# A change to a kernel

A Trainium2 kernel in Tile. Each change is traced through the code before it is run; then its result is given, and at the end why.

## The inputs

From the reference program:

~~~python
D_MODEL = 1024
BATCH = 1
SEQ = 256
DEPTH = 1
N_MEM = 256
NORM_EPS = 1e-6
NEG_INF = -1e30
MIX_WIDTH = D_MODEL
MOBA_WIDTH = MIX_WIDTH // 2
RET_WIDTH = MIX_WIDTH - MOBA_WIDTH
MOBA_HEAD_DIM = 64
MOBA_HEADS = MOBA_WIDTH // MOBA_HEAD_DIM
MOBA_BLOCK = 256
MOBA_TOPK = 3
MOBA_Q_BLOCK = 32
ROPE_THETA = 500000.0
ROPE_DIM = MOBA_HEAD_DIM // 4
RET_HEADS = 4
RET_V_DIM = RET_WIDTH // RET_HEADS
RET_QK_DIM = RET_V_DIM // 2
RET_CHUNK = 128
RET_THETA = 10000.0
CROSS_HEADS = 4
CROSS_HEAD_DIM = D_MODEL // CROSS_HEADS
D_FF = -(-8 * D_MODEL // (3 * 256)) * 256
W_MQ = MOBA_WIDTH
W_MK = MOBA_WIDTH
W_MV = MOBA_WIDTH
W_RQ = RET_HEADS * RET_QK_DIM
W_RK = RET_HEADS * RET_QK_DIM
W_RV = RET_WIDTH
W_RG = RET_WIDTH
IN_PROJ_WIDTH = W_MQ + W_MK + W_MV + W_RQ + W_RK + W_RV + W_RG
kernel_name = "hymba_moba_retnet_sandwich_layer"
_drawn_inputs = setup_inputs
def setup_inputs(seed: int = 0) -> dict:
    key = jax.random.key(seed)
    ks = jax.random.split(key, 16)
    def w(k, shape, fan_in):
        return jax.random.normal(k, shape, jnp.float32) * (fan_in ** -0.5)
    def gain(k):
        return 1.0 + 0.05 * jax.random.normal(k, (DEPTH, D_MODEL), jnp.float32)
    return {
        "x": jax.random.normal(ks[0], (BATCH, SEQ, D_MODEL), jnp.float32),
        "mem": jax.random.normal(ks[1], (BATCH, N_MEM, D_MODEL), jnp.float32),
        "g_pre_mix": gain(ks[2]),
        "w_in": w(ks[3], (DEPTH, D_MODEL, IN_PROJ_WIDTH), D_MODEL),
        "w_out": w(ks[4], (DEPTH, MIX_WIDTH, D_MODEL), MIX_WIDTH),
        "g_post_mix": gain(ks[5]),
        "g_pre_cross": gain(ks[6]),
        "g_mem": gain(ks[7]),
        "w_cq": w(ks[8], (DEPTH, D_MODEL, D_MODEL), D_MODEL),
        "w_ckv": w(ks[9], (DEPTH, D_MODEL, 2 * D_MODEL), D_MODEL),
        "w_co": w(ks[10], (DEPTH, D_MODEL, D_MODEL), D_MODEL),
        "g_post_cross": gain(ks[11]),
        "g_pre_ffn": gain(ks[12]),
        "w_gate_up": w(ks[13], (DEPTH, D_MODEL, 2 * D_FF), D_MODEL),
        "w_down": w(ks[14], (DEPTH, D_FF, D_MODEL), D_FF),
        "g_post_ffn": gain(ks[15]),
    }
def setup_inputs(seed=0):
    import zlib
    import numpy as np
    out = dict(_drawn_inputs(seed))
    spreads = {}
    factors = {}
    for name, (base, spread) in spreads.items():
        noise = np.random.default_rng([zlib.crc32(name.encode()), seed]).standard_normal(out[name].shape)
        drawn = base * np.exp(spread * noise) if base else spread * noise
        out[name] = __import__('jax').numpy.asarray(drawn.astype(out[name].dtype))
    for name, factor in factors.items():
        out[name] = (out[name] * factor).astype(out[name].dtype)
    return out
~~~

## The kernel

This version passes the check below. Parts that the changes do not touch are left out, as marked.

~~~python
from contextlib import ExitStack
import concourse.bass as bass
import concourse.tile as tile
from concourse import mybir
from concourse._compat import with_exitstack
F32 = mybir.dt.float32
F32R = mybir.dt.float32r
BF16 = mybir.dt.bfloat16
AF = mybir.ActivationFunctionType
ALU = mybir.AluOpType
AX = mybir.AxisListType
P = 128
D = 1024
EPS = 1e-6
MOBA_HEADS = 8
RET_HEADS = 4
CROSS_HEADS = 4
RING = 9
RAW = 6
FFN_Q = 64
HOMES = {0: ('hA', 'kT', None, None), 1: ('hB', 'qv', None, None), 2: ('hA', 'kT', 'ret', '21'),
         3: ('hB', 'qv', None, None), 4: ('hA', 'kT', 'ret', '12')}
SEVEN = tuple(HOMES)
ON_CHIP = (4, 3, 2, 1)
DMA_LOW = ()
HOME_LOADS = "late-pool"
USE = '0:1 0:2 1:1 1:2 r20 r21 0:5 0:6 0:3 0:7 0:4 1:5 d20 1:6 1:3 d21 1:7 d0 1:4 d1 2:1 d2 2:2 2:5 d3 2:6 2:3 d4 2:7 2:4 d5 3:1 d6 3:2 d7 3:5 d8 3:6 3:3 d9 3:7 d10 3:4 d11 4:1 d12 4:5 d13 4:2 4:6 d14 4:3 4:7 d15 4:4'.split()
SPLIT = '0:1 0:2 1:1 1:2 r20 0:5 r21 0:3 0:6 0:7 0:4 1:5 d20 1:3 1:6 d21 1:7 d0 1:4 d1 2:1 2:2 d2 2:5 2:3 d3 2:6 d4 2:7 d5 2:4 3:1 d6 3:2 d7 3:5 d8 3:3 3:6 d9 3:7 d10 3:4 d11 4:1 d12 4:2 4:5 d13 4:3 4:6 d14 4:7 d15 4:4'.split()
DOWN_END = (16, 17, 18, 19)
FIRST_OUT = (0, 512, 768, 1024)
LAST_OUT = (0, 768, 1024)
ROW_TILES = tuple(int(what[1:]) for what in USE if what[0] == "r")
ROWS_AT = FFN_Q
SEVEN_AT = ROWS_AT + 2 * len(ROW_TILES)
DOWN_AT = SEVEN_AT + 8 * len(SEVEN)
WAIT = {
    "cpb0": 2, "cpb1": 1, "cpv0": 7, "cpv1": 1, "cu0": 3, "cu1": 4, "ex_c0": 2, "ex_c1": 1, "ex_m00": 0,
    "ex_m10": 0, "ex_m11": 5, "f0_0": 8, "f0_1": 5, "g_add": 1, "g_silu": 5, "gate0": 3, "gate1": 6,
    "gp1": 5, "gp2": 0, "k_add": 0, "k_hl": 3, "lag": 2, "ret": 20, "low": 6, "mq": 0, "mb": 0, "mrow": 4, "ms": 21, "mst": 5,
    "nm_c0": 6, "nm_c1": 7, "nm_m00": 5, "nm_m10": 5, "nm_m11": 5, "pace": 58, "pv1": 2, "q_hl": 1, "ro0": 7,
    "ro1": 8, "rope_k0": 4, "rope_k1": 10, "rope_q0": 5, "rope_q1": 8, "rope_r0": 4, "rope_r1": 9, "rs": 0,
    "sc_c0": 0, "sc_c1": 0, "u0": 4, "u1": 3, "u2": 2, "u_add": 4, "u_mul": 4, "u_hl": 4, "xa_cross0": 0, "xa_cross1": 1,
    "xa_mix0": 8, "xa_mix1": 4, "near": 18, "now": 5, "sum": 3, "ts": 0, "ts0": 1, "ts1": 0, "s_silu": 4, "s_t0": 4, "s_mul": 1, "s_t1": 1, "xd": 4, "xh_cross0": 1, "xh_cross1": 1, "xh_mix0": 2, "xh_mix1": 2, "xn0": 2, "xn1": 2, "hold0": 1, "hold": 2, "hold_low": 3,
    "xs": 11, "fg0": 4, "fg1": 0, "xw_cross0": 4, "xw_cross1": 3, "xw_mix0": 4, "xw_mix1": 0,
}
WARM = 9
EARLY = 4
C_ID, C_MASK, C_MCOS, C_MSIN, C_RCOS, C_RSIN, C_DEC, C_END = 0, 128, 384, 416, 448, 576, 704, 1728
@with_exitstack
def tile_hybrid_layer(
    ctx: ExitStack,
    tc: tile.TileContext,
    gx: bass.AP,
# ... lines 54 to 60 left out
):
    nc = tc.nc
    ctx.enter_context(tc.manual_schedule())
    cpool = ctx.enter_context(tc.tile_pool(name="cpool", bufs=1))
    hlp = ctx.enter_context(tc.tile_pool(name="hlp", bufs=RING))
    rawp = ctx.enter_context(tc.tile_pool(name="rawp", bufs=RAW))
    stp = ctx.enter_context(tc.tile_pool(name="stp", bufs=1))
    t2k = ctx.enter_context(tc.tile_pool(name="t2k", bufs=7))
    p4 = ctx.enter_context(tc.tile_pool(name="p4", bufs=2))
    pt4 = ctx.enter_context(tc.tile_pool(name="pt4", bufs=3))
    actp = ctx.enter_context(tc.tile_pool(name="actp", bufs=1))
    sm = ctx.enter_context(tc.tile_pool(name="sm", bufs=12))
    psS = ctx.enter_context(tc.tile_pool(name="psS", bufs=1, space=bass.MemoryType.PSUM))
    psB = ctx.enter_context(tc.tile_pool(name="psB", bufs=3, space=bass.MemoryType.PSUM))
    psC = ctx.enter_context(tc.tile_pool(name="psC", bufs=1, space=bass.MemoryType.PSUM))
    def tok(t):
        return slice(t * P, (t + 1) * P)
    def tmp2k(name):
        return t2k.tile([P, 512], F32, tag="t2k", name=name)
    def small(name):
        return sm.tile([P, 8], F32, tag="sm", name=name)
    turn = [0]
    def accS(name, slot=None):
        if slot is None:
            slot = turn[0]
            turn[0] = (slot + 1) % 4
        return psS.tile([P, 512], F32, tag=f"S{slot}", name=name)
    def accB(name):
        return psB.tile([P, 512], F32, tag="B", name=name)
    def accC(name):
        return psC.tile([P, 4, P], F32, tag="C", name=name)
    cst = cpool.tile([P, C_DEC], F32, tag="cst", name="cst")
    gains = cpool.tile([P, 32], F32, tag="gains", name="gains")
    xg = t2k.tile([P, 512], F32, tag="t2k", name="xg")
    gp = gains.rearrange("p (g k) -> p g k", g=4)
    x_sb = cpool.tile([P, 2, D], F32, tag="x", name="x_sb")
    junk = cpool.tile([P, D], BF16, tag="junk", name="junk")
    mhalf = cpool.tile([P, 8], F32, tag="mhalf", name="mhalf")
# ... lines 99 to 103 left out
    T = {}
    rstd = {}
    emitted = set()
    def need(*keys):
        missing = [k for k in keys if k not in emitted]
        assert not missing, missing
    def st_tile(name, tag):
        T[f"{name}_k"] = stp.tile([P, 8, 512], F32R, tag=tag, name=name)
        T[name] = T[f"{name}_k"].rearrange("p k (s m) -> p s k m", s=2)
    raws, hls = {}, {}
    items = [("w", q) for q in range(FFN_Q)]
    queue = []
    sums = {}
    def load_home(engine, g, home, part, w):
        if part == 0:
            sums[(g, home)] = actp.tile([P, 2, D], F32, tag=home, name=f"sum_{home}{g}")
        engine.dma_start(sums[(g, home)][:, part, :], weights[w])
    def load_weight():
        if not queue:
            return
        q = queue.pop(0)
        kind, w = items[q][:2]
        if kind == "w":
            raws[q] = rawp.tile([P, D], F32, tag="raw", name=f"raw{q}")
            nc.sync.dma_start(raws[q], weights[w])
        else:
            for key in firsts[q]:
                if key[:2] not in follows:
                    load_home(nc.sync, *key)
            load_weight()
    homes = {}
    ringed = []
    split_at = {}
    keep = {}
    beside = {}
    firsts, follows, released = {}, {}, {}
    def free_home(q, i):
        if len(ringed) < RING or last_use[ringed[-RING]] + WAIT["lag"] <= i:
            return "hl"
        if q >= FFN_Q and ("oT", 7, 1) in emitted:
            for tag in ("qv", "kT", "ret", "hA", "hB"):
                if not keep[tag][0] - WAIT["ret"] < q <= keep[tag][1] and (tag not in homes or
                                                                           last_use[homes[tag]] + WAIT["lag"] <= i):
                    return tag
        return None
    def split_weight(q, parts=1, home="hl"):
        kind = items[q][0]
        dma_low = kind == "w" and items[q][1] - DOWN_AT in DMA_LOW
        if kind == "w":
            raw = raws.pop(q)
        else:
            g, tag, part = items[q][2:5]
            raw = sums[(g, tag)][:, part, :]
        if home == "hl":
            ringed.append(q)
            h = hlp.tile([P, 2, D], F32R, tag="hl", name=f"hl{q}")
        else:
            homes[home] = q
            h = actp.tile([P, 2, D], F32R, tag=home, name=f"hl{q}")
        w = D // parts
        for i in range(parts):
            n = slice(i * w, (i + 1) * w)
            nc.scalar.activation(h[:, 0, n], raw[:, n], AF.Copy)
            if dma_low:
                nc.scalar.activation(h[:, 1, n], h[:, 0, n].bitcast(F32), AF.Copy, scale=-1.0)
                nc.gpsimd.dma_start(h[:, 1, n], weights[items[q][1]], accum_op=ALU.add)
            else:
                nc.vector.tensor_tensor(out=h[:, 1, n], in0=raw[:, n], in1=h[:, 0, n].bitcast(F32), op=ALU.subtract)
        hls[q] = h
        split_at[q] = step_no[0]
        if kind != "w":
            plus, more = items[q][5:7]
            if plus is not None:
                nc.vector.tensor_tensor(out=raw, in0=raw, in1=sums[(g, plus)][:, part, :], op=ALU.add)
            if more is not None:
                nc.gpsimd.dma_start(raw, weights[more], accum_op=ALU.add)
            for key in released.get(q, ()):
                load_home(nc.gpsimd if HOME_LOADS == "late-pool" else nc.sync, *key)
        if kind == "w":
            load_weight()
    def inv_rms(key, ss0, ss1=None, n=1):
        v = small(f"v_{key}")
        if ss1 is None:
            nc.vector.tensor_scalar(v[:, :n], ss0, EPS, None, op0=ALU.add)
        else:
            nc.vector.tensor_scalar(v[:, :n], ss0, ss1, EPS, op0=ALU.add, op1=ALU.add)
        r = cpool.tile([P, 8], F32, tag=f"r_{key}", name=f"r_{key}")
        nc.gpsimd.tensor_tensor(out=r[:, :n], in0=v[:, :n], in1=mhalf[:, :n], op=ALU.pow)
        rstd[key] = r
        return r
    def mean_square(dst, src, n):
        nc.scalar.activation(junk[:, :n], src, AF.Square, scale=1.0 / 32.0, accum_out=dst)
    def gain_split(name, g, src, k):
        dst, cols = T[name], slice(0, 256)
        gain = (xg if name == "xT" else gains)[:, 8 * g + k:8 * g + k + 1]
        emitted.update(((name, k, 0), (name, k, 1)))
        nc.scalar.activation(dst[:, 0, k, cols], src, AF.Copy, scale=gain)
        nc.vector.scalar_tensor_tensor(dst[:, 1, k, cols], src, gain, dst[:, 0, k, cols].bitcast(F32), op0=ALU.mult,
                                       op1=ALU.subtract)
    def split4(name, k0, t, c, n=4):
        dst = T[name][:, 0] if name == "fT" else T[name]
        nc.scalar.activation(dst[:, 0, k0:k0 + n, tok(t)], c[:, :n, :], AF.Copy)
        nc.vector.tensor_tensor(out=dst[:, 1, k0:k0 + n, tok(t)], in0=c[:, :n, :],
                                in1=dst[:, 0, k0:k0 + n, tok(t)].bitcast(F32), op=ALU.subtract)
        emitted.update((name, k, t) for k in range(k0, k0 + n))
    def evac(dst, acc, r):
        nc.scalar.activation(dst, acc, AF.Copy, scale=r)
    def row_rms(key):
        T[f"R_{key}"] = cpool.tile([P, 256], F32, tag="R", name=f"R_{key}")
        c = accC(f"c_R_{key}")
        for t in range(2):
            nc.tensor.transpose(c[:, t, :], rstd[f"{key}{t}"][:, 0:1].to_broadcast([P, P]), ident)
        nc.scalar.activation(T[f"R_{key}"], c[:, 0:2, :].rearrange("p t k -> p (t k)"), AF.Copy)
    active = []
    step_no = [0]
    resumed = [0]
    def spawn(gen, wait=0):
        active.append([step_no[0] + wait, gen])
    def run_side():
        for item in list(active):
            while item[0] <= step_no[0]:
                resumed[0] += 1
                try:
                    item[0] = step_no[0] + next(item[1])
                except StopIteration:
                    active.remove(item)
                    break
    def moba_qk(kind, t, acc):
        nat = tmp2k(f"nat_{kind}{t}")
        evac(nat, acc, rstd[f"x{t}"][:, 0:1])
# ... lines 234 to 250 left out
    def softmax_unit(key, n, keys, scale, fill, row=None, finish=None, after=None):
# ... lines 252 to 258 left out
        p = p4.tile([P, D], F32, tag="p4", name=f"p_{key}")
# ... lines 260 to 279 left out
        if finish is None:
            pt = pt4.tile([P, 8, P], F32, tag="pt4", name=f"ptT_{key}")
# ... lines 282 to 293 left out
    def masked_banks(t, g):
        keys = P * (t + 1)
        mask = cst[:, C_MASK + 256 - keys:C_MASK + 256]
        T[f"s_m{t}{g}"] = [accS(f"s_m{t}{g}{e}", e) for e in range(2)]
        wide = mask[:, None, :].to_broadcast([P, 512 // keys, keys])
        one, two = [s.rearrange("p (h k) -> p h k", k=keys) for s in T[f"s_m{t}{g}"]]
        nc.scalar.activation(one, wide, AF.Copy)
        nc.vector.tensor_copy(two, wide)
        yield 0
    def moba_unit(t, g, after=None):
# ... lines 304 to 320 left out
    def moba_units():
        yield from moba_unit(0, 0, masked_banks(1, 0))
        yield WAIT["u1"]
        yield from moba_unit(1, 0, masked_banks(1, 1))
        yield WAIT["u2"]
        yield from moba_unit(1, 1)
# ... lines 327 to 399 left out
        on = tmp2k(f"on{t}")
# ... lines 401 to 405 left out
    def ret_gate(t, acc):
        sg = tmp2k(f"rsg{t}")
        nc.scalar.activation(sg, acc, AF.Silu, scale=rstd[f"x{t}"][:, 0:1])
        on = T[f"ron{t}"]
        nc.vector.tensor_tensor(out=on, in0=on, in1=sg, op=ALU.mult)
        yield WAIT[f"gate{t}"]
        c = accC(f"c_ro{t}")
        for j in range(4):
            nc.tensor.transpose(c[:, j, :], on[:, j * P:(j + 1) * P], ident)
        split4("mixT", 4, t, c)
    posts = {}
    def load_gpost(i, wait=0):
        if wait:
            yield wait
        g = cpool.tile([P, D], F32, tag="gpost", name=f"gpost{i}")
        nc.sync.dma_start(g, gpost[i:i + 1, :].to_broadcast([P, D]))
        T["gpost"] = g
        yield 0
    def post_half(stage, t, half, acc):
        key = f"{stage}{t}"
        if key not in posts:
            posts[key] = (small(f"ss_{key}"), [None, None])
        ss, cg = posts[key]
        mean_square(ss[:, half:half + 1], acc, 512)
        cg[half] = tmp2k(f"cg_{key}{half}")
        nc.vector.tensor_tensor(out=cg[half], in0=acc, in1=T["gpost"][:, half * 512:(half + 1) * 512], op=ALU.mult)
    def post_add(stage, t):
        ss, cg = posts.pop(f"{stage}{t}")
        r = inv_rms(f"p_{stage}{t}", ss[:, 0:1], ss[:, 1:2])
        for half in range(2):
            xs = x_sb[:, t, half * 512:(half + 1) * 512]
            nc.vector.scalar_tensor_tensor(xs, cg[half], r[:, 0:1], xs, op0=ALU.mult, op1=ALU.add)
    def post_and_pre(stage, t, g, dst_name, key):
# ... lines 439 to 444 left out
        dst = T[dst_name]
        src = x_sb[:, t, :]
        if stage == "cross":
            src = p4.tile([P, D], F32, tag="p4", name=f"xn{t}")
# ... lines 449 to 465 left out
        if stage == "cross" and t == 1 and SEVEN:
            spawn(token_sums(), WAIT["ts"])
    def tri(dst, a, b, start, stop):
        nc.tensor.matmul(dst, a[0], b[0], start=start, stop=False, skip_group_check=True)
        nc.tensor.matmul(dst, a[0], b[1], start=False, stop=False, skip_group_check=True)
        nc.tensor.matmul(dst, a[1], b[0], start=False, stop=stop, skip_group_check=True)
    def hi_lo(hi, lo, src):
        nc.scalar.activation(hi, src, AF.Copy)
        nc.vector.tensor_tensor(out=lo, in0=src, in1=hi.bitcast(F32), op=ALU.subtract)
    def half_tiles(name):
        return [pt4.tile([P, 4, 256], F32R, tag="pt4", name=f"{name}{i}") for i in range(2)]
    def cross_unit(t):
        def fill(s):
            qh, ql, kh, kl = T["cqh"], T["cql"], T["ckh"], T["ckl"]
            for h in range(4):
                for kk in range(2):
                    k = 2 * h + kk
                    tri(s[h // 2][:, (h % 2) * 256:(h % 2 + 1) * 256],
                        (qh[:, k, tok(t)], ql[k // 4][:, k % 4, tok(t)]), (kh[:, k, :], kl[:, k, :]), kk == 0, kk == 1)
                if h == 1:
                    yield WAIT[f"sc_c{t}"]
            emitted.add(f"cs{t}")
        def finish(b, src):
            if "pth" not in T:
                need("cs0", "cs1")
                T["pth"] = actp.tile([P, 8, 256], F32R, tag="ret", name="pth")
                T["ptl"] = half_tiles("ptl")
            hi_lo(T["pth"][:, 4 * b:4 * b + 4, tok(t)], T["ptl"][b][:, :, tok(t)], src)
            emitted.add(f"pc{t}{b}")
# ... lines 495 to 510 left out
    def ffn_gate_T(i, acc):
        buf = tmp2k(f"sg{i}")
        T[f"sg{i}"] = buf
        sg = buf[:, 0:256]
        nc.scalar.activation(sg, acc[:, 256:512], AF.Copy)
        yield WAIT["g_add"]
        nc.vector.tensor_tensor(out=sg, in0=acc[:, 0:256], in1=sg, op=ALU.add)
        yield WAIT["g_silu"]
        nc.scalar.activation(sg, sg, AF.Silu)
        emitted.add(f"sg{i}")
    def ffn_up_T(i, acc):
# ... lines 522 to 530 left out
        if i == 20:
            T["f5"] = p4.tile([P, 2, 2, 256], F32R, tag="p4", name="f5")
        dst = T["f5"] if i >= 20 else T["fT"][:, (i // 4) % 2]
# ... lines 534 to 537 left out
    def token_sums():
        T["comb"] = [(pt4 if i < 3 else p4).tile([P, 2, 4, P], F32R, tag="pt4" if i < 3 else "p4", name=f"comb{i}")
                     for i in range(4)]
        for i in range(4):
# ... lines 542 to 545 left out
            nc.vector.tensor_tensor(out=pair, in0=T["x2T"][:, 0, ks, :].bitcast(F32), in1=T["x2T"][:, 1, ks, :].bitcast(F32),
                                    op=ALU.add)
# ... lines 548 to 556 left out
            yield WAIT["ts1"]
    def token_operand(m, i):
        plain_k = {1: (2 * i, 0), 2: (2 * i + 1, 0), 4: (2 * i + 1, 1)}
        if m in plain_k:
            k, t = plain_k[m]
            return T["x2T"][:, 0, k, tok(t)], T["x2T"][:, 1, k, tok(t)]
        need(f"comb{i}")
        c = {7: 0, 5: 1, 6: 2, 3: 3}[m]
        return T["comb"][i][:, 0, c, :], T["comb"][i][:, 1, c, :]
    def f_store(g, t, f):
        c = accC(f"c_f{g}_{t}")
        for i in range(4):
            nc.tensor.transpose(c[:, i, :], f[:, i * P:(i + 1) * P], ident)
        dst = T["fT"][:, g % 2]
        nc.scalar.activation(dst[:, 0, :, tok(t)], c, AF.Copy)
        nc.vector.tensor_tensor(out=dst[:, 1, :, tok(t)], in0=c, in1=dst[:, 0, :, tok(t)].bitcast(F32), op=ALU.subtract)
        emitted.update(("fT", 4 * g + i, t) for i in range(4))
        emitted.difference_update(("fT", 4 * g - 8 + i, t) for i in range(4))
    parts = {}
    def seven_done(g, m, acc):
        if m in (1, 5, 6):
            parts[(g, m)] = tmp2k(f"s{m}_{g}")
            nc.scalar.activation(parts[(g, m)], acc, AF.Copy)
        elif m == 2:
            f = parts[(g, 1)]
            nc.vector.tensor_tensor(out=f, in0=acc, in1=f, op=ALU.add)
            yield WAIT["s_silu"]
            nc.scalar.activation(f, f, AF.Silu)
            emitted.add(("silu", g))
        elif m == 3:
            need(("silu", g))
            f = parts[(g, 6)]
            nc.vector.tensor_tensor(out=f, in0=acc, in1=f, op=ALU.subtract)
            nc.vector.tensor_tensor(out=f, in0=f, in1=parts[(g, 1)], op=ALU.mult)
            yield WAIT["s_t0"]
            f_store(g, 0, f)
        elif m == 7:
            nc.vector.tensor_tensor(out=parts[(g, 5)], in0=parts[(g, 5)], in1=acc, op=ALU.subtract)
        else:
            sg = tmp2k(f"sg1_{g}")
            nc.scalar.activation(sg, acc, AF.Silu)
            yield WAIT["s_mul"]
            nc.vector.tensor_tensor(out=sg, in0=parts[(g, 5)], in1=sg, op=ALU.mult)
            yield WAIT["s_t1"]
            f_store(g, 1, sg)
        yield 0
    def final(t, n):
        nc.sync.dma_start(out[tok(t), n], x_sb[:, t, n])
# ... lines 605 to 627 left out
    def out_done(c, t, acc):
        post_half("mix", t, c, acc)
        if c == 1:
            spawn(post_and_pre("mix", t, 1, "x1T", "x1"))
            if t == 1:
                spawn(load_gpost(1, WAIT["gp1"]))
    def k_done(i, acc):
        kf = tmp2k(f"kf{i}")[:, 0:256]
        nc.scalar.activation(kf, acc[:, 256:512], AF.Copy)
        yield WAIT["k_add"]
        nc.vector.tensor_tensor(out=kf, in0=acc[:, 0:256], in1=kf, op=ALU.add)
        nc.vector.tensor_tensor(out=kf, in0=kf, in1=T["R_mem"], op=ALU.mult)
        yield WAIT["k_hl"]
        hi_lo(T["ckh"][:, i, :], T["ckl"][:, i, :], kf)
    def cq_done(i, acc):
        qf = tmp2k(f"qf{i}")[:, 0:256]
        nc.scalar.activation(qf, acc[:, 256:512], AF.Copy)
        yield WAIT["k_add"]
        nc.vector.tensor_tensor(out=qf, in0=acc[:, 0:256], in1=qf, op=ALU.add)
        yield WAIT["k_hl"] if i < 7 else WAIT["q_hl"]
        hi_lo(T["cqh"][:, i, :], T["cql"][i // 4][:, i % 4, :], qf)
        emitted.add(f"cq{i}")
        if i == 7:
            need(*[f"cq{k}" for k in range(8)])
            for t in range(2):
                spawn(cross_unit(t), WAIT[f"cu{t}"])
    def v_done(c, t, acc):
        if "cvh" not in T:
            need("cs0", "cs1")
            T["cvh"] = actp.tile([P, 2, D], F32R, tag="kT", name="cvh")
            T["cvl"] = actp.tile([P, 2, D], F32R, tag="qv", name="cvl")
        n = slice(c * 512, (c + 1) * 512)
        r = rstd[f"mem{t}"][:, 0:1]
        evac(T["cvh"][:, t, n], acc, r)
        nc.vector.scalar_tensor_tensor(T["cvl"][:, t, n], acc, r, T["cvh"][:, t, n].bitcast(F32), op0=ALU.mult,
                                       op1=ALU.subtract)
        if t == 1:
            spawn(cross_pv(c), WAIT[f"cpv{c}"])
    def co_done(c, t, acc):
        post_half("cross", t, c, acc)
        if c == 1:
            spawn(post_and_pre("cross", t, 3, "x2T", "x2"))
            if t == 1:
                spawn(load_gpost(2, WAIT["gp2"]))
    def down_done(half, acc):
        if half == 0:
            post_half("ffn", 0, 0, acc)
            return
        ss, cg = posts.pop("ffn0")
        mean_square(ss[:, 1:2], acc, 512)
        r = inv_rms("p_ffn0", ss[:, 0:1], ss[:, 1:2])
        cg[1] = tmp2k("cg_ffn01")
        nc.vector.tensor_tensor(out=cg[1], in0=acc, in1=T["gpost"][:, 512:1024], op=ALU.mult)
        for h in range(2):
            xs = x_sb[:, 0, h * 512:(h + 1) * 512]
            nc.vector.scalar_tensor_tensor(xs, cg[h], r[:, 0:1], xs, op0=ALU.mult, op1=ALU.add)
        for a, b in zip(FIRST_OUT, FIRST_OUT[1:]):
            final(0, slice(a, b))
    ends = []
    def last_done(a, b, src):
        if not ends:
            T["cg"] = p4.tile([P, D], F32, tag="p4", name="cg_ffn1")
# ... lines 690 to 704 left out
    steps = []
    nq = [0]
    def col_steps(order, tiles, done, st, skip=0):
        count, seen = {}, {}
        for c, _ in order:
# ... lines 710 to 713 left out
        for i, t in seqs:
# ... lines 715 to 719 left out
            steps.append(("col", base + i, t, st, kp, (c, t), s == 0, s + 1 == count[c], done))
    def row_steps(tiles, done, st):
        for i in tiles:
            for half in range(2):
                steps.append(("row", nq[0], half, st, i, done))
            nq[0] += 1
    def plain(chunks):
        return [(c, kp) for c in chunks for kp in range(4)]
# ... lines 728 to 730 left out
    def mark(name):
        starts[name] = len(steps)
# ... lines 733 to 752 left out
    col_steps([(0, 0), (0, 1), (1, 0), (1, 1), (0, 2), (0, 3), (1, 2), (1, 3)], first_then, co_done, "oT")
    mark("ffn")
    def gu_done(i, acc):
        return ffn_up_T(i - 100, acc) if i >= 100 else ffn_gate_T(i, acc)
    def add(q_item):
        items.append(q_item)
        return len(items) - 1
    def seven_items(g, w0):
        b = {"11": w0, "12": w0 + 2, "21": w0 + 4, "22": w0 + 6}
        one, two, three = HOMES[g][:3]
        held = HOMES[g][3] if three else None
        here = g in ON_CHIP
        plus = {1: three if held == "12" else None, 5: two if here else None, 6: three if held == "21" else None,
                3: three if held == "12" else None}
        more = {1: "12", 5: "22", 6: "21", 3: "12"}
        chain = {m: (kind, w, home, plus.get(m), None if plus.get(m) else more.get(m))
                 for m, kind, w, home in ((1, "first", "11", one), (3, "first", "22", two), (5, "sum", None, one),
                                          (6, "sum", None, one), (7, "sum", None, two), (4, "sum", None, one))}
        if held == "21":
            chain[2] = ("first", "21", three, None, None)
        if held == "12":
            for part in range(2):
                beside[(g, one, part)] = (three, b["12"] + part)
        made = {(2, part): ("w", b["21"] + part) for part in range(2)}
        for m, (kind, source, home, plus, more) in chain.items():
            for part in range(2):
                made[(m, part)] = (kind, b[source] + part if source else None, g, home, part, plus,
                                   None if more is None else b[more] + part, m)
        return made
    def seven_step(g, m, part, q):
        acc = {1: "X", 6: "X", 7: "X", 4: "X", 2: "Z", 5: "Y", 3: "Y"}[m]
        begin = part == 0 and m in (1, 2, 5)
        steps.append(("seven", q, g, m, part, acc, begin))
    place = {}
    made = {g: seven_items(g, SEVEN_AT + 8 * n) for n, g in enumerate(SEVEN)}
    for what in SPLIT + [f"d{k}" for k in DOWN_END]:
        if what[0] == "r":
            w = ROWS_AT + 2 * ROW_TILES.index(int(what[1:]))
            place[what] = [add(("w", w + up)) for up in range(2)]
        elif what[0] == "d":
            place[what] = add(("w", DOWN_AT + int(what[1:])))
        else:
            place[what] = [add(made[int(what[0])][(int(what[2]), part)]) for part in range(2)]
# ... lines 796 to 808 left out
    for q, k in blocks:
        steps.append(("down", q, 0, k // 4, k % 4, (0, 1)))
    for half, piece in ((1, (0, 256)), (0, (0, 512)), (1, (256, 512))):
        for q, k in blocks:
            steps.append(("down", q, 1, k // 4, k % 4, (half,), piece))
    NQ = len(items)
    for tag in ("qv", "kT", "ret", "hA", "hB"):
        kept = [q for q, item in enumerate(items) if item[0] != "w" and tag in (item[3], item[5])]
        keep[tag] = (kept[0], kept[-1]) if kept else (1000, 1000)
    loads, last_read = {}, {}
    for q, item in enumerate(items):
        if item[0] == "w":
            continue
        kind, w, g, home, part, plus = item[:6]
        if kind == "first":
            firsts[q] = [(g, home, part, w)]
            if (g, home, part) in beside:
                firsts[q].append((g, beside[(g, home, part)][0], part, beside[(g, home, part)][1]))
            for key in firsts[q]:
                loads.setdefault(key[:2], []).append(key)
        for h in (home, plus):
            if h:
                last_read[(g, h)] = q
    if HOME_LOADS != "early":
        for home in ("kT", "qv", "ret", "hA", "hB"):
            users = [key for key in loads if key[1] == home]
            for a, b in zip(users, users[1:]):
                follows[b] = a
                released.setdefault(last_read[a], []).extend(sorted(loads[b], key=lambda k: k[2]))
    last_use, first_use = {}, {}
    for i, s in enumerate(steps):
        last_use[s[1]] = i
        first_use.setdefault(s[1], i)
    due = {NQ: len(steps)}
    for q in reversed(range(NQ)):
        due[q] = min(first_use[q], due[q + 1] - 1)
    after = {}
    for q, item in enumerate(items):
# ... lines 847 to 849 left out
    raws[0] = rawp.tile([P, D], F32, tag="raw", name="raw0")
    nc.scalar.dma_start(raws[0][:, 0:512], weights[0, :, 0:512])
    xr = [p4.tile([P, 4, 256], F32, tag="p4", name=f"xr{i}") for i in range(2)]
# ... lines 853 to 855 left out
    def one(n):
        return nc.const_aps.tensor(1.0, [P, n], BF16)
    for _ in range(WARM):
        nc.tensor.matmul(warm, one(P), one(512), start=True, stop=True)
    qv = actp.tile([P, 2048], F32, tag="qv", name="qv")
    T["qT"] = qv[:, 0:1024].rearrange("p (j m) -> p j m", j=4)
    T["mv"] = qv[:, 1024:2048].rearrange("p (t d) -> p t d", t=2)
    kr = actp.tile([P, 2048], F32, tag="kT", name="kr")
# ... lines 864 to 866 left out
    rvd = actp.tile([P, 2048], F32, tag="ret", name="rvd")
# ... lines 868 to 871 left out
    raws[1] = rawp.tile([P, D], F32, tag="raw", name="raw1")
# ... lines 873 to 882 left out
    def x_split(*ks):
        for k in ks:
            gain_split("xT", 0, xr[k // 4][:, k % 4, :], k)
    def mem_stats():
        mn = []
        for t in range(2):
            m = pt4.tile([P, D], F32, tag="pt4", name=f"memn{t}")
# ... lines 890 to 900 left out
    def x_load():
        for t in range(2):
            nc.sync.dma_start(x_sb[:, t, :], x[tok(t), :])
        nc.sync.dma_start(cst[:, :C_DEC], consts[:, :C_DEC])
        yield 0
    def x_stats():
        nc.vector.tensor_copy(gains, xg[:, 0:32])
        for t in range(2):
            ss = small(f"ss_x{t}")
            mean_square(ss[:, 0:1], x_sb[:, t, :], D)
            inv_rms(f"x{t}", ss[:, 0:1])
        yield 0
    def mem_split():
        mr = [p4.tile([P, 4, 256], F32, tag="p4", name=f"mr{i}") for i in range(2)]
        for i in range(2):
            nc.sync.dma_start(mr[i], memT[:, 4 * i:4 * i + 4, :])
        yield 4
        st_tile("memT", "stA")
        for k in range(8):
            gain_split("memT", 2, mr[k // 4][:, k % 4, :], k)
            yield 1
    raw = raws.pop(0)
    hls[0] = hlp.tile([P, 2, D], F32R, tag="hl", name="hl0")
    ringed.append(0)
    for c in range(2):
# ... lines 926 to 929 left out
        else:
            nc.scalar.activation(hls[0][:, 0, n], raw[:, n], AF.Copy)
        nc.vector.tensor_tensor(out=hls[0][:, 1, n], in0=raw[:, n], in1=hls[0][:, 0, n].bitcast(F32), op=ALU.subtract)
    load_weight()
    x_split(1)
    split_weight(1, 2)
    x_split(2, 3)
    opening = {4: lambda: x_split(4, 5), 7: lambda: x_split(6, 7)}
    late = {WAIT["xd"]: x_load, WAIT["xs"]: x_stats, WAIT["ms"]: mem_stats}
    pending_split = list(range(2, NQ))
    accs, downs = {}, {}
    for i, s in enumerate(steps):
        step_no[0] = i
        if i == starts["out"] - 2:
            spawn(mem_split(), 0)
        if i == starts["k"]:
            st_tile("x1T", "stB")
            T["ckh"] = actp.tile([P, 8, 256], F32R, tag="kT", name="ckh")
            T["ckl"] = actp.tile([P, 8, 256], F32R, tag="qv", name="ckl")
        if i == starts["cq"]:
            T["cqh"] = actp.tile([P, 8, 256], F32R, tag="ret", name="cqh")
# ... lines 951 to 954 left out
            st_tile("x2T", "stA")
        if i == starts["ffn"]:
            f = stp.tile([P, 2, 2, 4, 256], F32R, tag="stB", name="fT")
# ... lines 958 to 968 left out
        elif s[0] == "col":
# ... lines 970 to 974 left out
            for kk in range(2):
# ... lines 976 to 980 left out
                nc.tensor.matmul(acc, xh, h[:, 1, kk, :], start=False, stop=False)
                nc.tensor.matmul(acc, xl, h[:, 0, kk, :], start=False, stop=(last and kk == 1))
            if last:
                del accs[key]
                done(key[0], t, acc)
        elif s[0] == "row":
            _, q, half, st, nt, done = s
            if half == 0:
                accs["row"] = (accS if st == "x2T" else accB)(f"acc{i}")
            acc = accs["row"]
            if half == 0:
                need(*[(st, k, t) for k in range(8) for t in range(2)])
            wide, narrow = (range(6), ()) if half == 0 else (range(6, 8), range(8))
            if q % 2:
# ... lines 995 to 1009 left out
        elif s[0] == "down":
            _, q, t, j, kk, halves = s[:6]
            c0, c1 = s[6] if len(s) > 6 else (0, 512)
            for half in halves:
# ... lines 1014 to 1026 left out
                nc.tensor.matmul(bank, fh, wl, start=False, stop=False, skip_group_check=True)
                nc.tensor.matmul(bank, fl, wh, start=False, stop=last, skip_group_check=True)
                if last and t:
                    last_done(half * 512 + c0, half * 512 + c1, bank)
                elif last:
                    down_done(half, acc)
        elif s[0] == "seven":
            _, q, g, m, part, name, begin = s
            if begin:
                accs[(g, name)] = accB(f"{name.lower()}{g}")
            acc = accs[(g, name)]
            h = hls[q].rearrange("p s (k n) -> p s k n", k=2)
            for kk in range(2):
                xh, xl = token_operand(m, 2 * part + kk)
                end = part == 1 and kk == 1
                for n, (a, w) in enumerate(((xh, 0), (xh, 1), (xl, 0))):
                    nc.tensor.matmul(acc, a, h[:, w, kk, :], start=begin and kk == 0 and n == 0, stop=end and n == 2,
                                     skip_group_check=True)
            if part == 1:
                spawn(seven_done(g, m, accs[(g, name)]))
        if i in opening:
            opening[i]()
        if i in late:
            spawn(late[i]())
        run_side()
        quiet = resumed[0] == 0
        resumed[0] = 0
        if pending_split:
            q = pending_split[0]
            paced = q <= 2 + WAIT["pace"] * 0.01 * i
            home = free_home(q, i)
            hold = 0 <= i - starts["ffn"] + WAIT["hold0"] < WAIT["hold"] and q - s[1] > WAIT["hold_low"]
            if q >= FFN_Q:
# ... lines 1060 to 1068 left out
def _layout(inputs):
    import numpy as np
    a = {k: np.asarray(v) for k, v in inputs.items()}
    def cols(w, c0, order, n=512):
        return [w[kp * 256:(kp + 1) * 256, c0:c0 + n].reshape(2, P, n).transpose(1, 0, 2).reshape(P, 2 * n)
                for kp in order]
# ... lines 1075 to 1085 left out
    def rows(w, i):
        return [w[:, i * P:(i + 1) * P].reshape(8, P, P).transpose(1, 0, 2).reshape(P, D)]
# ... lines 1088 to 1098 left out
    def gate_up(tiles):
        return [b for i in tiles for b in rows(gu, i) + rows(gu, ff // P + i)]
    def quarter(k_half, c0):
        ks = [2 * i + k_half for i in range(4)]
        return [np.concatenate([gu[k * P:(k + 1) * P, c0:c0 + 512] for k in ks[2 * b:2 * b + 2]], axis=1) for b in range(2)]
    def seven(j):
        return [b for k_half in range(2) for c0 in (512 * j, ff + 512 * j) for b in quarter(k_half, c0)]
    blocks += gate_up(ROW_TILES)
# ... lines 1107 to 1109 left out
    weights = np.stack(blocks)
    def tiles_T(v):
        return np.ascontiguousarray(v[0].T.reshape(8, P, 256).transpose(1, 0, 2))
# ... lines 1113 to 1145 left out
def kernel(**inputs):
# ... lines 1147 to 1152 left out
    for name, v in _layout(inputs).items():
        arrays[f"in_{name}_dram"] = v
        args.append(nc.dram_tensor(f"in_{name}_dram", v.shape, _mybir.dt.from_np(v.dtype), kind="ExternalInput").ap())
    args.append(nc.dram_tensor("out_0_dram", (256, D), _mybir.dt.float32, kind="ExternalOutput").ap())
# ... lines 1157 to 1161 left out
~~~

## The check

Each version is built for the chip and then run in the instruction-level simulator with its race detector on. The run must end, and the outputs must be finite and agree with the reference within bounds. A version can fail by a data race, a semaphore race, a deadlock, NaN or inf, wrong values, a read of memory that it has not written, or a refusal by the build. The simulator fills memory that was never written with NaN and refuses most reads of bytes that still belong to an earlier tile. Tile gives a tile its slot at its first write; tiles of one tag take their slots in the order in which the code first writes them, while other ready work may be reordered; a deadlock over slots is found when the kernel is built.

## Change 1, to the kernel above

~~~diff
--- before.py
+++ after.py
@@ -18,14 +18,13 @@
 RING = 9
 RAW = 6
 FFN_Q = 64
-HOMES = {0: ('hA', 'kT', None, None), 1: ('hB', 'qv', None, None), 2: ('hA', 'kT', 'ret', '21'),
-         3: ('hB', 'qv', None, None), 4: ('hA', 'kT', 'ret', '12')}
+HOMES = {0: (None, None, None, None), 1: ('kT', 'ret', 'qv', '21'), 2: ('qv', 'kT', 'ret', '21'), 3: ('qv', 'kT', 'ret', '21'), 4: ('kT', 'qv', 'ret', '12')}
 SEVEN = tuple(HOMES)
-ON_CHIP = (4, 3, 2, 1)
+ON_CHIP = (3, 4, 2, 1)
+HOME_LOADS = "late-pool"
 DMA_LOW = ()
-HOME_LOADS = "late-pool"
-USE = '0:1 0:2 1:1 1:2 r20 r21 0:5 0:6 0:3 0:7 0:4 1:5 d20 1:6 1:3 d21 1:7 d0 1:4 d1 2:1 d2 2:2 2:5 d3 2:6 2:3 d4 2:7 2:4 d5 3:1 d6 3:2 d7 3:5 d8 3:6 3:3 d9 3:7 d10 3:4 d11 4:1 d12 4:5 d13 4:2 4:6 d14 4:3 4:7 d15 4:4'.split()
-SPLIT = '0:1 0:2 1:1 1:2 r20 0:5 r21 0:3 0:6 0:7 0:4 1:5 d20 1:3 1:6 d21 1:7 d0 1:4 d1 2:1 2:2 d2 2:5 2:3 d3 2:6 d4 2:7 d5 2:4 3:1 d6 3:2 d7 3:5 d8 3:3 3:6 d9 3:7 d10 3:4 d11 4:1 d12 4:2 4:5 d13 4:3 4:6 d14 4:7 d15 4:4'.split()
+USE = '0:1 0:2 r20 r21 1:1 0:5 0:6 0:3 0:7 0:4 d20 1:2 d21 1:5 d0 1:6 d1 1:3 d2 1:7 d3 1:4 2:1 2:2 d4 2:5 2:6 2:3 2:7 d5 2:4 3:1 3:2 d7 d9 d6 d8 3:5 3:6 3:3 3:7 d10 3:4 d11 d12 d13 d14 4:1 4:5 4:2 4:6 4:3 4:7 d15 4:4'.split()
+SPLIT = '0:1 0:2 r20 r21 1:1 0:5 0:6 0:3 0:7 0:4 d20 1:2 d21 1:5 d0 1:3 1:6 d1 1:7 d2 1:4 d3 2:1 2:2 d4 2:5 2:3 2:6 2:4 2:7 d5 3:2 3:1 d7 d6 d9 d8 3:5 3:3 3:6 3:4 3:7 d10 d12 d11 d14 d13 4:1 4:2 4:5 4:6 4:3 d15 4:7 4:4'.split()
 DOWN_END = (16, 17, 18, 19)
 FIRST_OUT = (0, 512, 768, 1024)
 LAST_OUT = (0, 768, 1024)
@@ -34,14 +33,15 @@
 SEVEN_AT = ROWS_AT + 2 * len(ROW_TILES)
 DOWN_AT = SEVEN_AT + 8 * len(SEVEN)
 WAIT = {
+    "made0": 130, "made1": 200, "kept0": 12, "kept1": 12, "gap0": 2, "gap1": 2, "spare": 1,
     "cpb0": 2, "cpb1": 1, "cpv0": 7, "cpv1": 1, "cu0": 3, "cu1": 4, "ex_c0": 2, "ex_c1": 1, "ex_m00": 0,
     "ex_m10": 0, "ex_m11": 5, "f0_0": 8, "f0_1": 5, "g_add": 1, "g_silu": 5, "gate0": 3, "gate1": 6,
-    "gp1": 5, "gp2": 0, "k_add": 0, "k_hl": 3, "lag": 2, "ret": 20, "low": 6, "mq": 0, "mb": 0, "mrow": 4, "ms": 21, "mst": 5,
+    "gp1": 5, "gp2": 0, "k_add": 0, "k_hl": 3, "lag": 2, "ret": 9, "low": 6, "mq": 0, "mb": 0, "mrow": 4, "ms": 21, "mst": 5,
     "nm_c0": 6, "nm_c1": 7, "nm_m00": 5, "nm_m10": 5, "nm_m11": 5, "pace": 58, "pv1": 2, "q_hl": 1, "ro0": 7,
     "ro1": 8, "rope_k0": 4, "rope_k1": 10, "rope_q0": 5, "rope_q1": 8, "rope_r0": 4, "rope_r1": 9, "rs": 0,
     "sc_c0": 0, "sc_c1": 0, "u0": 4, "u1": 3, "u2": 2, "u_add": 4, "u_mul": 4, "u_hl": 4, "xa_cross0": 0, "xa_cross1": 1,
-    "xa_mix0": 8, "xa_mix1": 4, "near": 18, "now": 5, "sum": 3, "ts": 0, "ts0": 1, "ts1": 0, "s_silu": 4, "s_t0": 4, "s_mul": 1, "s_t1": 1, "xd": 4, "xh_cross0": 1, "xh_cross1": 1, "xh_mix0": 2, "xh_mix1": 2, "xn0": 2, "xn1": 2, "hold0": 1, "hold": 2, "hold_low": 3,
-    "xs": 11, "fg0": 4, "fg1": 0, "xw_cross0": 4, "xw_cross1": 3, "xw_mix0": 4, "xw_mix1": 0,
+    "xa_mix0": 8, "xa_mix1": 4, "near": 18, "now": 5, "sum": 3, "ts": 2, "ts0": 1, "ts1": 3, "s_silu": 4, "s_t0": 4, "s_mul": 1, "s_t1": 1, "xd": 4, "xh_cross0": 1, "xh_cross1": 1, "xh_mix0": 2, "xh_mix1": 2, "xn0": 2, "xn1": 1, "hold0": 1, "hold": 2, "hold_low": 3,
+    "xs": 11, "fg0": 4, "fg1": 0, "xw_cross0": 4, "xw_cross1": 2, "xw_mix0": 4, "xw_mix1": 0,
 }
 WARM = 9
 EARLY = 4
@@ -70,6 +70,7 @@
     pt4 = ctx.enter_context(tc.tile_pool(name="pt4", bufs=3))
     actp = ctx.enter_context(tc.tile_pool(name="actp", bufs=1))
     sm = ctx.enter_context(tc.tile_pool(name="sm", bufs=12))
+    hbm = ctx.enter_context(tc.tile_pool(name="hbm", bufs=1, space=bass.MemoryType.DRAM))
     psS = ctx.enter_context(tc.tile_pool(name="psS", bufs=1, space=bass.MemoryType.PSUM))
     psB = ctx.enter_context(tc.tile_pool(name="psB", bufs=3, space=bass.MemoryType.PSUM))
     psC = ctx.enter_context(tc.tile_pool(name="psC", bufs=1, space=bass.MemoryType.PSUM))
@@ -118,6 +119,9 @@
         if part == 0:
             sums[(g, home)] = actp.tile([P, 2, D], F32, tag=home, name=f"sum_{home}{g}")
         engine.dma_start(sums[(g, home)][:, part, :], weights[w])
+    made_in = {}
+    def source(w):
+        return made_in[w][:] if w in made_in else weights[w]
     def load_weight():
         if not queue:
             return
@@ -125,7 +129,7 @@
         kind, w = items[q][:2]
         if kind == "w":
             raws[q] = rawp.tile([P, D], F32, tag="raw", name=f"raw{q}")
-            nc.sync.dma_start(raws[q], weights[w])
+            nc.sync.dma_start(raws[q], source(w))
         else:
             for key in firsts[q]:
                 if key[:2] not in follows:
@@ -134,21 +138,23 @@
     homes = {}
     ringed = []
     split_at = {}
-    keep = {}
+    ret_kept = [1000, 1000]
     beside = {}
     firsts, follows, released = {}, {}, {}
     def free_home(q, i):
         if len(ringed) < RING or last_use[ringed[-RING]] + WAIT["lag"] <= i:
             return "hl"
         if q >= FFN_Q and ("oT", 7, 1) in emitted:
-            for tag in ("qv", "kT", "ret", "hA", "hB"):
-                if not keep[tag][0] - WAIT["ret"] < q <= keep[tag][1] and (tag not in homes or
-                                                                           last_use[homes[tag]] + WAIT["lag"] <= i):
+            for tag in ("qv", "kT", "ret") if q < FFN_Q + 8 else ("ret",) if not ret_kept[0] - WAIT["ret"] < q <= ret_kept[1] else ():
+                if tag not in homes or last_use[homes[tag]] + WAIT["lag"] <= i:
+                    return tag
+        if q >= FFN_Q and i >= starts["ffn"] - WAIT["spare"]:
+            for tag in ("hA", "hB"):
+                if tag not in homes or last_use[homes[tag]] + WAIT["lag"] <= i:
                     return tag
         return None
     def split_weight(q, parts=1, home="hl"):
         kind = items[q][0]
-        dma_low = kind == "w" and items[q][1] - DOWN_AT in DMA_LOW
         if kind == "w":
             raw = raws.pop(q)
         else:
@@ -164,11 +170,7 @@
         for i in range(parts):
             n = slice(i * w, (i + 1) * w)
             nc.scalar.activation(h[:, 0, n], raw[:, n], AF.Copy)
-            if dma_low:
-                nc.scalar.activation(h[:, 1, n], h[:, 0, n].bitcast(F32), AF.Copy, scale=-1.0)
-                nc.gpsimd.dma_start(h[:, 1, n], weights[items[q][1]], accum_op=ALU.add)
-            else:
-                nc.vector.tensor_tensor(out=h[:, 1, n], in0=raw[:, n], in1=h[:, 0, n].bitcast(F32), op=ALU.subtract)
+            nc.vector.tensor_tensor(out=h[:, 1, n], in0=raw[:, n], in1=h[:, 0, n].bitcast(F32), op=ALU.subtract)
         hls[q] = h
         split_at[q] = step_no[0]
         if kind != "w":
@@ -574,14 +576,15 @@
         emitted.difference_update(("fT", 4 * g - 8 + i, t) for i in range(4))
     parts = {}
     def seven_done(g, m, acc):
-        if m in (1, 5, 6):
+        if m == 1:
+            accs[(g, "Z")] = accB(f"z{g}")
+            nc.scalar.activation(accs[(g, "Z")], acc, AF.Copy)
+        elif m in (5, 6):
             parts[(g, m)] = tmp2k(f"s{m}_{g}")
             nc.scalar.activation(parts[(g, m)], acc, AF.Copy)
         elif m == 2:
-            f = parts[(g, 1)]
-            nc.vector.tensor_tensor(out=f, in0=acc, in1=f, op=ALU.add)
-            yield WAIT["s_silu"]
-            nc.scalar.activation(f, f, AF.Silu)
+            f = parts[(g, 1)] = tmp2k(f"s1_{g}")
+            nc.scalar.activation(f, acc, AF.Silu)
             emitted.add(("silu", g))
         elif m == 3:
             need(("silu", g))
@@ -757,6 +760,9 @@
     def add(q_item):
         items.append(q_item)
         return len(items) - 1
+    def ready_items(w0):
+        at = {1: w0, 2: w0 + 4, 3: w0 + 6}
+        return {(m, part): ("w", at[m] + part if m in at else -(2 * m + part)) for m in range(1, 8) for part in range(2)}
     def seven_items(g, w0):
         b = {"11": w0, "12": w0 + 2, "21": w0 + 4, "22": w0 + 6}
         one, two, three = HOMES[g][:3]
@@ -781,10 +787,11 @@
         return made
     def seven_step(g, m, part, q):
         acc = {1: "X", 6: "X", 7: "X", 4: "X", 2: "Z", 5: "Y", 3: "Y"}[m]
-        begin = part == 0 and m in (1, 2, 5)
-        steps.append(("seven", q, g, m, part, acc, begin))
+        for kk in range(2):
+            steps.append(("seven", q, g, m, part, acc, part == 0 and kk == 0 and m in (1, 5), kk))
     place = {}
-    made = {g: seven_items(g, SEVEN_AT + 8 * n) for n, g in enumerate(SEVEN)}
+    made = {g: seven_items(g, SEVEN_AT + 8 * n) if HOMES[g][0] else ready_items(SEVEN_AT + 8 * n)
+            for n, g in enumerate(SEVEN)}
     for what in SPLIT + [f"d{k}" for k in DOWN_END]:
         if what[0] == "r":
             w = ROWS_AT + 2 * ROW_TILES.index(int(what[1:]))
@@ -812,9 +819,9 @@
         for q, k in blocks:
             steps.append(("down", q, 1, k // 4, k % 4, (half,), piece))
     NQ = len(items)
-    for tag in ("qv", "kT", "ret", "hA", "hB"):
-        kept = [q for q, item in enumerate(items) if item[0] != "w" and tag in (item[3], item[5])]
-        keep[tag] = (kept[0], kept[-1]) if kept else (1000, 1000)
+    kept = [q for q, item in enumerate(items) if item[0] != "w" and "ret" in (item[3], item[5])]
+    if kept:
+        ret_kept[:] = kept[0], kept[-1]
     loads, last_read = {}, {}
     for q, item in enumerate(items):
         if item[0] == "w":
@@ -830,7 +837,7 @@
             if h:
                 last_read[(g, h)] = q
     if HOME_LOADS != "early":
-        for home in ("kT", "qv", "ret", "hA", "hB"):
+        for home in ("kT", "qv", "ret"):
             users = [key for key in loads if key[1] == home]
             for a, b in zip(users, users[1:]):
                 follows[b] = a
@@ -910,6 +917,17 @@
             mean_square(ss[:, 0:1], x_sb[:, t, :], D)
             inv_rms(f"x{t}", ss[:, 0:1])
         yield 0
+    def block_sums(part):
+        w0 = SEVEN_AT + 8 * SEVEN.index(0) + part
+        a = actp.tile([P, 2, D], F32, tag="hA", name=f"pa{part}")
+        b = actp.tile([P, 2, D], F32, tag="hB", name=f"pb{part}")
+        for dst, w in ((a[:, 0], w0), (a[:, 1], w0 + 2), (b[:, 0], w0 + 6), (b[:, 1], w0 + 4)):
+            nc.sync.dma_start(dst, weights[w])
+        yield WAIT[f"kept{part}"]
+        for m, dst, other in ((5, a[:, 0], a[:, 1]), (7, a[:, 1], b[:, 0]), (6, b[:, 0], a[:, 0]), (4, b[:, 1], b[:, 0])):
+            nc.vector.tensor_tensor(out=dst, in0=dst, in1=other, op=ALU.add)
+            yield WAIT[f"gap{part}"]
+            nc.sync.dma_start(made_in[-(2 * m + part)][:], dst)
     def mem_split():
         mr = [p4.tile([P, 4, 256], F32, tag="p4", name=f"mr{i}") for i in range(2)]
         for i in range(2):
@@ -935,6 +953,9 @@
     split_weight(1, 2)
     x_split(2, 3)
     opening = {4: lambda: x_split(4, 5), 7: lambda: x_split(6, 7)}
+    for m in (5, 7, 6, 4):
+        for part in range(2):
+            made_in[-(2 * m + part)] = hbm.tile([P, D], F32, tag=f"s{m}{part}", name=f"s{m}{part}")
     late = {WAIT["xd"]: x_load, WAIT["xs"]: x_stats, WAIT["ms"]: mem_stats}
     pending_split = list(range(2, NQ))
     accs, downs = {}, {}
@@ -986,7 +1007,7 @@
         elif s[0] == "row":
             _, q, half, st, nt, done = s
             if half == 0:
-                accs["row"] = (accS if st == "x2T" else accB)(f"acc{i}")
+                accs["row"] = accB(f"acc{i}")
             acc = accs["row"]
             if half == 0:
                 need(*[(st, k, t) for k in range(8) for t in range(2)])
@@ -1031,23 +1052,25 @@
                 elif last:
                     down_done(half, acc)
         elif s[0] == "seven":
-            _, q, g, m, part, name, begin = s
+            _, q, g, m, part, name, begin, kk = s
             if begin:
                 accs[(g, name)] = accB(f"{name.lower()}{g}")
             acc = accs[(g, name)]
             h = hls[q].rearrange("p s (k n) -> p s k n", k=2)
-            for kk in range(2):
-                xh, xl = token_operand(m, 2 * part + kk)
-                end = part == 1 and kk == 1
-                for n, (a, w) in enumerate(((xh, 0), (xh, 1), (xl, 0))):
-                    nc.tensor.matmul(acc, a, h[:, w, kk, :], start=begin and kk == 0 and n == 0, stop=end and n == 2,
-                                     skip_group_check=True)
-            if part == 1:
+            xh, xl = token_operand(m, 2 * part + kk)
+            end = part == 1 and kk == 1
+            for n, (a, w) in enumerate(((xh, 0), (xh, 1), (xl, 0))):
+                nc.tensor.matmul(acc, a, h[:, w, kk, :], start=begin and n == 0, stop=end and n == 2,
+                                 skip_group_check=True)
+            if end:
                 spawn(seven_done(g, m, accs[(g, name)]))
         if i in opening:
             opening[i]()
         if i in late:
             spawn(late[i]())
+        for part in range(2):
+            if i == WAIT[f"made{part}"]:
+                spawn(block_sums(part))
         run_side()
         quiet = resumed[0] == 0
         resumed[0] = 0
~~~

### Trace

1. The hunks in order.
- `HOMES`, `ON_CHIP`, `USE`, `SPLIT`: group 0 loses its homes. The order becomes `0:1 0:2 r20 r21 1:1 0:5 0:6 0:3 0:7 0:4 d20 1:2`.
- `WAIT`: adds `made0` 130, `made1` 200, `kept*` 12, `gap*` 2 and `spare` 1, and alters some waits.
- A DRAM pool `hbm` (bufs 1) and `made_in`/`source` change what `load_weight` reads.
- `free_home`: changes which of the tags qv, kT, ret, hA and hB may hold splits. `split_weight` loses the `dma_low` branch.
- `seven_done`: m=1 now copies X into a new PSUM tile Z from `accB`. m=2 applies Silu straight from Z.
- `ready_items` and `seven_step`: each seven item becomes two steps (kk 0 and 1), and `begin` holds only for m 1 and 5.
- `ret_kept` replaces `keep`, and the follow list loses hA and hB.
- `block_sums` uses tags hA and hB and writes the DRAM tiles.
- Row accumulators always use tag B.
- The seven matmul body handles one kk per step.

2. DMA_LOW removal. `DMA_LOW = ()`, so `dma_low` was always false and the retained `nc.vector.tensor_tensor` is the line that always ran. `HOME_LOADS` only moves. Both close.

3. The kk split. For m=1, part 0, kk 0, `begin` is true and n=0 gives `start=True`; the remaining eleven matmuls have start false. At part 1, kk 1, n=2, `stop` is true and `seven_done` is spawned. The twelve matmuls are the same as before.

4. Z seeded by ScalarE. `nc.scalar.activation(accs[(g, "Z")], acc, AF.Copy)` writes fp32 PSUM, which ScalarE may do. The matmuls of m=2 then have `start=False`. Do they add to the seed? The Trainium skill's PSUM page says that ScalarE writes leave the written-bits alone, and that a matmul without the clearing flag adds where the bit is set. It warns that only a zero seed is safe either way. A B bank last used by a full 512-column matmul group has its bits set in all columns. The seven groups write 512 columns on 128 partitions. The earlier users are partly in left-out lines, so Z0's bank stays unproved. No failure follows from this line alone.

5. Lifetimes of tag B. The pool is `psB`, `bufs=3`; `accB` always uses `tag="B"`. X of a group is written by m=1, 6, 7 and 4, because `acc = {1: "X", 6: "X", 7: "X", 4: "X", ...}` and `begin` is false for the last three. X therefore lives from g:1 to the Silu read of g:4. Z lives from the copy after g:1 to the Silu read after g:2. Y lives from g:5 through g:3.

6. The first trips over the slots, in `USE` order.
- `0:1`: X0 takes one slot. Its `seven_done` is spawned with wait 0 and `run_side()` runs in the same step, so Z0 takes a second.
- `0:2`: accumulates into Z0; the Silu is its last reader, so Z0 goes free.
- `r20 r21`: row tiles now call `accB`. They use the two slots besides X0 in turn, and their gate and up consumers release them.
- `1:1`: X1 takes a slot. At its last step `run_side()` issues the copy into Z1, which takes another. Held now: X0, X1, Z1.
- `0:5`: `begin` is true, so `accs[(g, name)] = accB("y0")`. Its first matmul needs a fourth slot.

7. Can one of the three come free before Y0's first matmul? X0 still has `0:6`, `0:7` and `0:4` to come on TensorE. X1 has `1:6`, `1:7`, `1:4`. Z1 has the `1:2` matmuls and the Silu, after `d20`. All of those matmuls are written after `0:5` on the same in-order TensorE stream under `manual_schedule()`, and the Silu reads what the `1:2` matmuls write. The Trainium skill's PSUM page says matmuls start and complete in program order. Y0 waits for a release that depends on matmuls behind it: a cycle.

8. Does the old count contradict this? Before, the order was `0:1 0:2 1:1 1:2 r20 r21 0:5`. Z was allocated only at m=2 and was consumed before `0:5`; rows of x2T used `accS`. At `0:5` the live set was X0, X1, Y0: exactly three. The new order delays `1:2` past `0:4` and allocates Z1 at the end of `1:1`, which makes four. The 8 PSUM banks are full (4 S, 3 B, 1 C), and no hunk raises `bufs=3`. The step builder is partly left out, but it builds from `USE`, and `0:5` before `1:2` is its stated order.

9. The DRAM tiles. Items before the ffn number `FFN_Q = 64`: 48 column blocks and 16 row blocks (k and cq), two steps each, so the ffn starts near step 128. `0:1`, `0:2`, `r20`, `r21` and `1:1` take 4 steps each, so `0:5` starts near 148. Its part 1 is read from `made_in[-11]` by `load_weight` before step 150. Who writes it? `block_sums(1)` is spawned at step 200, adds after `kept1` = 12, and stores at about 214. For part 0, the m=5 store is at about 144, while the raw ring loads several items ahead. So the part 1 load is written before its only producer: a second fault, a read of unwritten bytes if a run ever reached it.

10. hA and hB. `free_home` offers them from `starts["ffn"] - WAIT["spare"]`, about 127, and `block_sums(0)` takes the same bufs=1 tags at 130 without entering `homes`. A split that takes hA between 130 and the last store of `pa0` would put its VectorE subtract ahead of the `block_sums` adds that must release the slot. That is another possible slot cycle, dependent on which home the splits choose.

11. The DRAM operands are legal: `nc.sync.dma_start(made_in[...][:], dst)` is a plain fp32 SBUF-to-DRAM copy. The adds are VectorE fp32 in SBUF. No engine rule is broken there.

12. Weighing. The four live B tiles against three slots follow from printed lines on every schedule, and a cycle over slots is found during the build. The unwritten DRAM read would show itself by its data only in the run, so it should come later. The PSUM seed is a lesser doubt. The forecast is a deadlock at `0:5`, where Y0 waits for a B slot.

Verdict before the run: it deadlocks (chance of passing: 4 in 100).

### Result

The version deadlocked.

~~~text
DeadlockException: Deadlock detected!
Tile y0_2454 (needed by I-2455, InstMatmult from kernel.py::1063) is waiting for a slot of tag 'B' of pool 'psB' (bufs=3); all of that tag's slots are held by x0_2195, x1_2411, z1_2452.
Tile raw101_2501 (needed by I-2502, InstDMACopy from kernel.py::132) is waiting for a slot of tag 'raw' of pool 'rawp' (bufs=6); all of that tag's slots are held by raw83_2396, raw84_2418, raw87_2440, raw90_2461, raw95_2476, raw98_2493.
If the tiles on a line above must be live at the same time, raise bufs= for their tag or give some of them another tag.
  line 1180, in kernel: with _tile.TileContext(nc) as tc:
~~~

## Trying a fix

Steps 5 to 7 of the trace found this: `y0` needs a fourth slot of tag 'B' (bufs=3) while `x0`, `x1` and the early seeded `z1` hold all three. The `raw101` line only follows from the stalled splits. Step 9's late producers, `made0` and `made1`, are mended too.

~~~diff
--- before.py
+++ after.py
@@ -34,5 +34,5 @@
 DOWN_AT = SEVEN_AT + 8 * len(SEVEN)
 WAIT = {
-    "made0": 130, "made1": 200, "kept0": 12, "kept1": 12, "gap0": 2, "gap1": 2, "spare": 1,
+    "made0": 40, "made1": 70, "kept0": 12, "kept1": 12, "gap0": 2, "gap1": 2, "spare": 1,
     "cpb0": 2, "cpb1": 1, "cpv0": 7, "cpv1": 1, "cu0": 3, "cu1": 4, "ex_c0": 2, "ex_c1": 1, "ex_m00": 0,
     "ex_m10": 0, "ex_m11": 5, "f0_0": 8, "f0_1": 5, "g_add": 1, "g_silu": 5, "gate0": 3, "gate1": 6,
@@ -577,8 +577,5 @@
     parts = {}
     def seven_done(g, m, acc):
-        if m == 1:
-            accs[(g, "Z")] = accB(f"z{g}")
-            nc.scalar.activation(accs[(g, "Z")], acc, AF.Copy)
-        elif m in (5, 6):
+        if m in (5, 6):
             parts[(g, m)] = tmp2k(f"s{m}_{g}")
             nc.scalar.activation(parts[(g, m)], acc, AF.Copy)
@@ -1056,4 +1053,7 @@
             if begin:
                 accs[(g, name)] = accB(f"{name.lower()}{g}")
+            if m == 2 and part == 0 and kk == 0:
+                accs[(g, "Z")] = accB(f"z{g}")
+                nc.scalar.activation(accs[(g, "Z")], accs[(g, "X")], AF.Copy)
             acc = accs[(g, name)]
             h = hls[q].rearrange("p s (k n) -> p s k n", k=2)
@@ -1063,5 +1063,5 @@
                 nc.tensor.matmul(acc, a, h[:, w, kk, :], start=begin and n == 0, stop=end and n == 2,
                                  skip_group_check=True)
-            if end:
+            if end and m != 1:
                 spawn(seven_done(g, m, accs[(g, name)]))
         if i in opening:
~~~

Seeding Z just before the first matmul of `m == 2` leaves X0, X1 and Y0 live at `0:5`, exactly three; X is unchanged until `m == 6`. The block sums now end at steps 60 and 90, before the first load of item 74, and hA and hB are free by the ffn. Risks: left-out uses of hA or hB, split timing shifted through `quiet`, a home slot taken too early, and written-bits under the Z seed. Chance of passing: 72 in 100.

The patched version deadlocked.

~~~text
DeadlockException: Deadlock detected!
Tile sum_kT1_2082 (needed by I-2083, InstDMACopy from kernel.py::121) is waiting for a slot of tag 'kT' of pool 'actp' (bufs=1); all of that tag's slots are held by hl66_2064.
If the tiles on a line above must be live at the same time, raise bufs= for their tag or give some of them another tag.
  line 1180, in kernel: with _tile.TileContext(nc) as tc:
~~~

### A second try, on top of the first

The first try's fault is gone from the message; one over homes shows, which its shifted timing may have brought out. `split_weight` put item 66 in 'kT', as `free_home` now offers 'kT' to every `q < FFN_Q + 8`. The same tag is then wanted by `load_home` for `sum_kT1`, whose first items are 72 and 73 (`1:1`). Item 66 is read only by `0:2`; splits run ahead, so likely the ScalarE split of 72 waits on that load in front of ScalarE work that `0:2` needs, such as the Z0 seed. The old `keep` window barred this. A repair must keep splits off a home wanted soon: 'kT' goes from the list. 'ret' has the same slip: `91 - 9` lets items up to 82 in, while `sum_ret1` is loaded from split 81, so its margin returns to 20.

~~~diff
--- before.py
+++ after.py
@@ -37,5 +37,5 @@
     "cpb0": 2, "cpb1": 1, "cpv0": 7, "cpv1": 1, "cu0": 3, "cu1": 4, "ex_c0": 2, "ex_c1": 1, "ex_m00": 0,
     "ex_m10": 0, "ex_m11": 5, "f0_0": 8, "f0_1": 5, "g_add": 1, "g_silu": 5, "gate0": 3, "gate1": 6,
-    "gp1": 5, "gp2": 0, "k_add": 0, "k_hl": 3, "lag": 2, "ret": 9, "low": 6, "mq": 0, "mb": 0, "mrow": 4, "ms": 21, "mst": 5,
+    "gp1": 5, "gp2": 0, "k_add": 0, "k_hl": 3, "lag": 2, "ret": 20, "low": 6, "mq": 0, "mb": 0, "mrow": 4, "ms": 21, "mst": 5,
     "nm_c0": 6, "nm_c1": 7, "nm_m00": 5, "nm_m10": 5, "nm_m11": 5, "pace": 58, "pv1": 2, "q_hl": 1, "ro0": 7,
     "ro1": 8, "rope_k0": 4, "rope_k1": 10, "rope_q0": 5, "rope_q1": 8, "rope_r0": 4, "rope_r1": 9, "rs": 0,
@@ -146,5 +146,5 @@
             return "hl"
         if q >= FFN_Q and ("oT", 7, 1) in emitted:
-            for tag in ("qv", "kT", "ret") if q < FFN_Q + 8 else ("ret",) if not ret_kept[0] - WAIT["ret"] < q <= ret_kept[1] else ():
+            for tag in ("qv", "ret") if q < FFN_Q + 8 else ("ret",) if not ret_kept[0] - WAIT["ret"] < q <= ret_kept[1] else ():
                 if tag not in homes or last_use[homes[tag]] + WAIT["lag"] <= i:
                     return tag
~~~

With 'kT' kept for the sums, `sum_kT1` waits only for `cvh`, whose readers need no later weight. Items 64 to 71 may still use 'qv' and 'ret', and are read well before items 85 and 91 are due. Nine ring slots plus hA and hB should hold the rest. Left are shifted split timing in left-out lines, a later home cycle, the pool of seven t2k tiles and the written-bits under Z. Chance of passing: 66 in 100.

The patched version passed the check.

The runs confirm both slot faults; the patched version, not run on a chip, cures them for the check. It gives up 'kT' as a spare home and the early Z copy. "`91 - 9` lets items up to 82 in" is false: `1:5`, items 88 and 89, already names 'ret', so 79 was the limit, and `sum_ret1` is wanted at item 88, not first at 91. That it is loaded from split 82 rests on left-out lines. That edit and `made0`/`made1` are not proven alone; the ScalarE order was a guess at left-out lines. 'qv' has only the bound `q < FFN_Q + 8` and no window of its own, and below that bound 'ret' skips its window too.

## Why change 1 failed

The rule that decides both faults is the one on slots that the check states: a tile gets its slot at its first write, and first writes of one tag keep the code's order. Where an engine's order is fixed, as by `manual_schedule()` here, a slot whose last reader needs work queued behind the waiting instruction never comes free unless another slot of the tag does first. For tag 'B', the old kernel was safe because it finished group 1's second product before `0:5` and took Z only at that product.

The second fault is the same rule on a home with `bufs=1`. A split that takes a home shortly before a sum is loaded into it makes the load wait for the split's matmuls. If the split of that sum is then queued before ScalarE work that those matmuls need, the wait closes into a cycle. The old `keep` windows covered every home; the change kept one for 'ret' alone. Which ScalarE work closed the cycle rests on left-out lines.

On a chip. The build stops while the instructions are being ordered, so no program exists and nothing reaches a chip.

The trace in hindsight. The forecast was right for the version as changed. Steps 5 to 7 decided it by counting live tiles against `bufs=3`, and they hold. The trace did not name the home fault that the first try met: step 10 looked at hA and hB, not at 'kT'.

Step 9's second fault was not run: the m=5, part 1 store near step 214 against a use near 150. The step counts lean on the partly left-out `col_steps`. In the patched version `"made0": 40, "made1": 70` move that store to about 84 and end the sums near step 90, before hA and hB are offered, so step 10's doubt is closed by timing alone; `source` still has no test of the issue order. Step 4's seeded Z stands in the patched version, so the pass answers it only for the simulator. Step 6's release of the row banks rests partly on left-out lines.

To carry over. When a change allocates an accumulator earlier or reorders accumulation groups that share one PSUM tag, list the live tiles at each tile's first write, by whichever engine, and compare them with `bufs`. Where an engine's order is fixed, as by `manual_schedule()`, a release that needs work queued behind the waiting instruction cannot free the slot for that instruction. Where a guard over buffers is narrowed, as `keep` was to `ret_kept`, ask of each buffer that lost it who takes it next.
